# A change to a kernel

A Trainium2 kernel in Tile for eight cores. Each change is traced through the code before it is run; then its result is given, and at the end why.

## The inputs

From the reference program:

~~~python
D_MODEL = 1024
BATCH = 1
SEQ = 512
DEPTH = 2
GRID_W = 64
N_MEM = 256
HEAD_DIM = 64
NA_HEADS = 6
NA_KH = 8
NA_KW = 16
DIL_PAIRS = ((128, 1), (512, 4), (2048, 16))
DIL_HEADS_PER_GROUP = 2
DIL_HEADS = 6
MEM_HEADS = 4
D_A = 384
D_B = 384
D_B_OUT = 128
D_M = 256
N_BRANCH = 3
D_IN = 3 * D_A + 3 * D_B + D_M + N_BRANCH * D_MODEL
D_FF = 2816
CONV_W = 3
Q_BLOCK = 128
RMS_EPS = 1e-6
NEG_INF = -1e30
kernel_name = 'hybrid_na_dilated_mem_encoder'
_drawn_inputs = setup_float32
def setup_float32(seed: int = 0) -> dict:
    key = jax.random.key(0)
    ks = jax.random.split(key, 20)
    f32 = jnp.float32
    def nrm(k, shape, scale):
        return jax.random.normal(k, shape, f32) * scale
    def gain(k, shape):
        return 1.0 + 0.05 * jax.random.normal(k, shape, f32)
    return {
        'x': nrm(ks[0], (BATCH, SEQ, D_MODEL), 1.0),
        'mem': nrm(ks[1], (BATCH, N_MEM, D_MODEL), 1.0),
        'mem_norm_g': gain(ks[2], (D_MODEL,)),
        'g_pre_mix': gain(ks[3], (DEPTH, D_MODEL)),
        'w_in': nrm(ks[4], (DEPTH, D_MODEL, D_IN), D_MODEL ** -0.5),
        'rpb_na': nrm(ks[5], (DEPTH, NA_HEADS, 2 * NA_KH - 1, 2 * NA_KW - 1), 0.5),
        'w_mem_kv': nrm(ks[6], (DEPTH, D_MODEL, 2 * D_M), D_MODEL ** -0.5),
        'b_gate': nrm(ks[7], (DEPTH, N_BRANCH, D_MODEL), 0.1),
        'w_br_a': nrm(ks[8], (DEPTH, D_A, D_MODEL), D_A ** -0.5),
        'w_br_b': nrm(ks[9], (DEPTH, D_B_OUT, D_MODEL), D_B_OUT ** -0.5),
        'w_br_m': nrm(ks[10], (DEPTH, D_M, D_MODEL), D_M ** -0.5),
        'w_out': nrm(ks[11], (DEPTH, D_MODEL, D_MODEL), D_MODEL ** -0.5),
        'g_post_mix': gain(ks[12], (DEPTH, D_MODEL)),
        'g_pre_ffn': gain(ks[13], (DEPTH, D_MODEL)),
        'w_up': nrm(ks[14], (DEPTH, D_MODEL, 2 * D_FF), D_MODEL ** -0.5),
        'conv_w': nrm(ks[15], (DEPTH, CONV_W, 2 * D_FF), CONV_W ** -0.5),
        'conv_b': nrm(ks[16], (DEPTH, 2 * D_FF), 0.02),
        'w_down': nrm(ks[17], (DEPTH, D_FF, D_MODEL), D_FF ** -0.5),
        'g_post_ffn': gain(ks[18], (DEPTH, D_MODEL)),
    }
def setup_float32(seed=0):
    import zlib
    import numpy as np
    out = dict(_drawn_inputs(seed))
    spreads = {}
    factors = {}
    for name, (base, spread) in spreads.items():
        noise = np.random.default_rng([zlib.crc32(name.encode()), seed]).standard_normal(out[name].shape)
        drawn = base * np.exp(spread * noise) if base else spread * noise
        out[name] = __import__('jax').numpy.asarray(drawn.astype(out[name].dtype))
    for name, factor in factors.items():
        out[name] = (out[name] * factor).astype(out[name].dtype)
    return out
def setup_inputs():
    return {k: jnp.asarray(v).astype(jnp.bfloat16) for k, v in setup_float32(0).items()}
~~~

## The kernel

This version passes the check below. Parts that the changes do not touch are left out, as marked.

~~~python
import ml_dtypes
import numpy as np
import concourse.bass as bass
from concourse import mybir
BF = mybir.dt.bfloat16
F32 = mybir.dt.float32
ACTF = mybir.ActivationFunctionType
ALU = mybir.AluOpType
D = 1024
S = 512
EPS = 1e-6
NEG = -1e30
# ... lines 13 to 15 left out
LNEXP = "natural_log_exp_and_others"
EXPTANH = "exp_and_others"
GELU = "gelu_apprx_tanh_and_others"
def input_shard_spec():
    return {"x": (None, ("core_a", "core_b", "hbm"), None)}
def _tables():
    p = np.arange(128)
    a = (p // 64)[:, None, None]
    cq = (p % 64)[:, None, None]
    dr = np.arange(15)[None, :, None]
    ck = np.arange(64)[None, None, :]
    v = (64 * (dr - 7 - a) + ck - cq).astype(np.float32)
    dist = np.abs(v)
    mask = np.zeros((8, 128, 15, 64), np.float32)
    cs = np.clip(cq - 8, 0, 48)
    na = np.where((ck >= cs) & (ck < cs + 16), 0.0, NEG) + np.zeros_like(v)
    mask[0:3] = na
    for g, dil in enumerate((1, 4, 16)):
        ok = (dist <= 64 * dil) & (np.mod(dist, dil) == 0)
        mask[3 + g] = np.where(ok, 0.0, NEG)
    pc = np.zeros((8, 128, 8), np.float32)
    pc[0:6, :, 0] = 1.0
    pc[6:8, :, 1] = 1.0
    for g in range(3):
        for h in range(2):
            pc[3 + g, :, 2 + h] = -(2.0 ** (-8.0 * (2 * g + h + 1) / 6.0))
    pc[0:3, :, 4] = 1.0
    em = np.zeros((8, 2, 128), np.float32)
    for r in range(8):
        em[r, r // 4, (r % 2) * 64:(r % 2) * 64 + 64] = 1.0
    bf = ml_dtypes.bfloat16
    return mask.reshape(8 * 128, 960).astype(bf), pc.reshape(8 * 128, 8), em.reshape(8, 256).astype(bf)
def kernel(tc, ins, outs):
    nc = tc.nc
    mask_np, pc_np, em_np = _tables()
    mask_d = nc.inline_tensor(mask_np, name="masktab")
    pc_d = nc.inline_tensor(pc_np, name="pctab")
    em_d = nc.inline_tensor(em_np, name="emtab")
    id_d = nc.inline_tensor(np.eye(128).astype(ml_dtypes.bfloat16), name="idtab")
    from contextlib import ExitStack
    with ExitStack() as es:
        wp = es.enter_context(tc.sbuf_pool(name="wp", bufs=1))
# ... lines 58 to 70 stand in the diff
        def behind(ins, before, why):
            tc.add_manual_dep(ins.ins, before.ins.name, mybir.DependencyInfo(mybir.DependencyClass.NoSync, mybir.DependencyReason.DATA), reason=why)
        loads = []
        def ld(out, in_):
            d = nc.sync.dma_start(out=out, in_=in_)
            if loads:
                behind(d, loads[-1], "load order")
            loads.append(d)
            return d
        def act(*args, **kw):
            a = nc.scalar.activation(*args, **kw)
            if tables:
                behind(a, tables[-1], "table")
            acts.append(a)
        def table(name):
            t = nc.scalar.preload_act_table_set(name)
            for a in acts:
                behind(t, a, "table")
            if tables and not acts:
                behind(t, tables[-1], "table")
            acts.clear()
            tables.append(t)
        v3 = lambda t: t.rearrange("p (k t) -> p k t", t=64)
        table(LNEXP)
        x_sb = cp.tile([64, D], BF, name="x_sb")
        ld(x_sb[:], ins["x"][0, :, :])
        idb = cp.tile([128, 128], BF, name="idb")
        nc.scalar.dma_start(out=idb[:], in_=id_d[:, :])
        vec1 = cp.tile([128, 128], BF, name="vec1")
        nc.gpsimd.memset(vec1[:], 0.0)
        vrows = {"g_pre_mix": 0, "g_post_mix": 16, "g_pre_ffn": 32, "g_post_ffn": 48, "mem_norm_g": 64}
        nc.scalar.dma_start(out=vec1[0:16, :], in_=ins["g_pre_mix"][:, :].rearrange("l (k c) -> (l k) c", c=128))
        pid = nc.sync.partition_id()
# ... lines 104 to 109 stand in the diff
        def load_qkv(l, after=None):
            t = wp.tile([128, 3, 8, 128], BF, name="wqkv")
            if after is not None:
                after(t[0:1, 0, 0, 0:1])
            for i in range(3):
                ld(t[:, i, :, :], ins["w_in"][l, :, bass.ds(qcol + i * 384, 128)].rearrange("(k p) c -> p k c", p=128))
            wqkv[l] = t
        def load_gates(l):
            t = wp.tile([128, 8, 384], BF, name="wg")
            ld(t[:], ins["w_in"][l, :, bass.ds(pid * 384 + 2560, 384)].rearrange("(k p) c -> p k c", p=128))
            wg[l] = t
        def load_mid(l, after):
            t = wp.tile([128, 6, D], BF, name="wbr")
            after(t[0:1, 0, 0:1])
            ld(t[:, 0:3, :], ins["w_br_a"][l, :, :].rearrange("(k p) c -> p k c", p=128))
            ld(t[:, 3, :], ins["w_br_b"][l, :, :])
            ld(t[:, 4:6, :], ins["w_br_m"][l, :, :].rearrange("(k p) c -> p k c", p=128))
            wbr[l] = t
            t = wp.tile([128, 8, D], BF, name="wout")
            for j in range(4):
                ld(t[:, 2 * j:2 * j + 2, :], ins["w_out"][l, 256 * j:256 * j + 256, :].rearrange("(k p) c -> p k c", p=128))
            wout[l] = t
        def load_ffn(l, after):
            t = wp.tile([128, 2, 8, FC], BF, name="wup")
            after(t[0:1, 0, 0, 0:1])
            for half in range(2):
                ld(t[:, half, :, :], ins["w_up"][l, :, bass.ds(pid * FC + half * FF, FC)].rearrange("(k p) c -> p k c", p=128))
            wup[l] = t
            t = wp.tile([128, 3, D], BF, name="wdn")
            for j in range(3):
# ... lines 140 to 171 stand in the diff
        nc.vector.memset(ones[:], 1.0)
        vi = wp.tile([128, 960], mybir.dt.int32, name="wup")
        nc.gpsimd.iota(vi[:], [[1, 960]], base=-448, channel_multiplier=-1)
        def gexpand(ncols, rows, name, src):
            t = cp.tile([128, ncols, 64], BF, name=name)
            nc.vector.tensor_copy(t[:], src[:, rows:rows + ncols].unsqueeze(2).to_broadcast([128, ncols, 64]))
            return t
        gps = ttile()
        nc.tensor.transpose(gps[:, 0:16], vec1[0:16, :], idb[0:16, 0:16])
        gx = {}
# ... lines 182 to 187 stand in the diff
                h = a2.tile([128, KC * 64], BF, name="h")
                make_h(c, h)
                hs.append(h)
                ev.append(ap.tile([128, KC, 512], BF, name=f"ev{c}"))
            with tc.collective(replica_groups=GROUPS, shared_outs=[e[:] for e in ev], sems=2) as cc:
                incs = [cc.remote_dma_broadcast_einops(ev[c][:], v3(hs[c][:]), remote_sem=cc.sems[c], repeat="R p k t -> S p k (R t)") for c in range(2)]
# ... lines 194 to 200 stand in the diff
        act(junk[:], x_sb[:], ACTF.Square, accum_out=sx[:])
        act(sx[:], sx[:], ACTF.Ln, bias=eps[0:64, :], scale=1.0 / D)
        act(sx[:], sx[:], ACTF.Exp, scale=-0.5)
        xs = cp.tile([64, D], BF, name="xs")
        nc.vector.tensor_scalar(xs[:], x_sb[:], sx[:], None, op0=ALU.mult)
        xps = ttile()
        for k in range(8):
            nc.tensor.transpose(xps[:, k * 64:(k + 1) * 64], xs[:, k * 128:(k + 1) * 128], idb[0:64, 0:64])
# ... lines 209 to 217 stand in the diff
        cb = ins["conv_b"][:, :].rearrange("l (h c) -> (l h) c", h=2)
        for k in range(3):
# ... lines 220 to 239 stand in the diff
        for a in range(2):
            mj = cp.tile([128, D], BF, name="mj")
            act(mj[:], mem_sb[:, a, :], ACTF.Square, accum_out=ms[:, a:a + 1])
        act(ms[:], ms[:], ACTF.Ln, bias=eps[:], scale=1.0 / D)
        act(ms[:], ms[:], ACTF.Exp, scale=-0.5)
        mgp = ttile()
        nc.tensor.transpose(mgp[:, 0:128], vec1[:], idb[:])
        mgv = cp.tile([128, 8], F32, name="mgv")
        nc.vector.tensor_copy(mgv[:], mgp[:, 64:72])
        for a in range(2):
            nc.vector.tensor_scalar(mn[:, a, :], mem_sb[:, a, :], ms[:, a:a + 1], None, op0=ALU.mult)
            mp = ttile()
            for k in range(8):
                nc.tensor.transpose(mp[:, k * 128:(k + 1) * 128], mn[:, a, k * 128:(k + 1) * 128], idb[:])
            nc.vector.tensor_tensor(memT[:, :, a * 128:(a + 1) * 128], mp[:].rearrange("p (k t) -> p k t", t=128),
                                    mgv[:].unsqueeze(2).to_broadcast([128, 8, 128]), op=ALU.mult)
        kTm, vm = {}, {}
        def mem_kv(l):
            kTm[l] = cp.tile([128, 2, 256], BF, name="kTm")
            ps = ptile(pt)
            for k in range(8):
                nc.tensor.matmul(ps[:, 0:256], lhsT=wmkv[l][:, 0, k, :], rhs=memT[:, k, :], start=(k == 0), stop=(k == 7))
            nc.vector.tensor_scalar(kTm[l][:], ps[:, 0:256].unsqueeze(1).to_broadcast([128, 2, 256]), pc[:, 1:2], None, op0=ALU.mult)
            vm[l] = cp.tile([128, 2, 256], BF, name="vm")
            ps = ptile(pt)
            for a in range(2):
                for k in range(8):
                    nc.tensor.matmul(ps[:, a * 128:(a + 1) * 128], lhsT=memT[:, k, a * 128:(a + 1) * 128], rhs=wmkv[l][:, 1, k, :], start=(k == 0), stop=(k == 7))
            nc.vector.tensor_scalar(vm[l][:], ps[:, 0:256].unsqueeze(1).to_broadcast([128, 2, 256]), pc[:, 1:2], None, op0=ALU.mult)
        bias = cp.tile([128, 2, 960], F32, name="bias")
        alb = cp.tile([128, 2, 960], F32, name="alb")
        dist = wp.tile([128, 960], F32, name="wdn")
        nc.vector.scalar_tensor_tensor(dist[:], vi[:], -1.0, vi[:], op0=ALU.mult, op1=ALU.max)
        def make_bias(l):
            for h in range(2):
# ... lines 275 to 281 stand in the diff
        vec = cp.tile([128, 128], F32, name="vec")
        nc.vector.tensor_copy(vec[:], vps[:, 0:128])
        hb = cp.tile([128, 6], F32, name="hb")
        nc.vector.tensor_scalar(hb[:], vec[:, 72:78], 0.5, None, op0=ALU.mult)
        load_mid(0, lambda r: nc.gpsimd.tensor_copy(r, vec[0:1, 0:1]))
        for nm in ("g_post_mix", "g_pre_ffn", "g_post_ffn"):
# ... lines 288 to 336 stand in the diff
            for c in range(2):
# ... lines 338 to 356 stand in the diff
            def scores(t):
                out = []
                for h in range(2):
                    hp = slice(64 * h, 64 * h + 64)
                    ps = ptile(pm)
                    nc.tensor.matmul(ps[:], lhsT=qT[hp, t * 128:(t + 1) * 128], rhs=kT[hp, :], start=True, stop=True)
# ... lines 363 to 411 stand in the diff
            with tc.collective(replica_groups=GROUPS, shared_outs=[gr[:], mr[:], orv[:]], sems=3) as cc:
                i1 = cc.remote_dma_broadcast_einops(mr[:], mds[:].rearrange("p (s t) -> p s t", t=64), remote_sem=cc.sems[1], rearrange="R p S f -> S p R f")
                i2 = cc.remote_dma_broadcast_einops(orv[:], oT[:].rearrange("p (s t) -> p s t", t=64), remote_sem=cc.sems[2], rearrange="R p S f -> S p R f")
                i0 = cc.remote_dma_broadcast_einops(gr[:].rearrange("p r j t -> p r (j t)"), gs[:].rearrange("p r j t -> p r (j t)"), remote_sem=cc.sems[0], rearrange="R p S f -> S p R f")
                cc.wait_inc(cc.sems[1], i1, acquire=[mr[:]])
# ... lines 417 to 423 stand in the diff
                nc.tensor.matmul(mdp[:, i * 192:(i + 1) * 192], lhsT=emb[:, i * 128:(i + 1) * 128], rhs=mr[:, 3:6, :], start=True, stop=True)
            mdv = ap.tile([128, 384], F32, name="mdv")
            nc.vector.tensor_copy(mdv[:], mdp[:, 0:384])
            mm = lambda g: mdv[:, 64 * g:64 * g + 64]
            mx = ap.tile([128, 64], F32, name="mx")
            nc.vector.tensor_tensor(mx[:], mm(0), mm(1), op=ALU.max)
            nc.vector.tensor_tensor(mx[:], mx[:], mm(2), op=ALU.max)
            ew = ap.tile([128, 3, 64], F32, name="ew")
            nc.vector.tensor_tensor(ew[:], v3(mdv[:, 0:192]), bc(mx, 3), op=ALU.subtract)
            act(ew[:], ew[:], ACTF.Exp)
            table(LNEXP)
            nc.vector.tensor_tensor(ew[:], ew[:], v3(mdv[:, 192:384]), op=ALU.mult)
            sw = ap.tile([128, 64], F32, name="sw")
            nc.vector.tensor_tensor(sw[:], ew[:, 0, :], ew[:, 1, :], op=ALU.add)
            nc.vector.tensor_tensor(sw[:], sw[:], ew[:, 2, :], op=ALU.add)
            nc.vector.reciprocal(sw[:], sw[:])
            ob = ap.tile([128, 3, 64], F32, name="ob")
            nc.vector.tensor_tensor(ob[:], ew[:], orv[:, 3:6, :], op=ALU.mult)
            nc.vector.tensor_tensor(ob[:, 0, :], ob[:, 0, :], ob[:, 1, :], op=ALU.add)
            nc.vector.tensor_tensor(ob[:, 0, :], ob[:, 0, :], ob[:, 2, :], op=ALU.add)
            od = ap.tile([128, 64], BF, name="od")
            nc.vector.tensor_tensor(od[:], ob[:, 0, :], sw[:], op=ALU.mult)
            srcs = {0: [(k, orv[:, k, :]) for k in range(3)], 2: [(4, orv[:, 6, :]), (5, orv[:, 7, :])], 1: [(3, od[:])]}
            mg = ap.tile([128, 512], BF, name="mg")
            brp = {b: ptile(pm) for b in (0, 2, 1)}
            for c in range(2):
                cs = slice(c * 256, (c + 1) * 256)
                parts = []
                for b in (0, 2, 1):
                    ks = srcs[b]
                    ps = brp[b]
                    for i, (kt, r) in enumerate(ks):
                        for n in range(4 * c, 4 * c + 4):
                            nc.tensor.matmul(ps[:, n * 64:(n + 1) * 64], lhsT=wbr[l][:, kt, n * 128:(n + 1) * 128], rhs=r,
                                             start=(c == 0 and i == 0 and n == 0), stop=(i == len(ks) - 1), skip_group_check=True)
                    g = gr[:].rearrange("p r j t -> p (r j) t")[:, 8 * b + 4 * c:8 * b + 4 * c + 4, :]
                    m = ap.tile([128, 256], BF, name=f"m{b}{c}")
                    nc.vector.tensor_tensor(v3(m[:]), v3(ps[:, cs]), g, op=ALU.mult)
# ... lines 462 to 477 stand in the diff
            fs = []
            for j in range(3):
                n = 128 if j < 2 else 96
                us = []
                pss = [ptile(pm) for _ in range(2)]
                for c, half in ((0, 0), (0, 1), (1, 0), (1, 1)) if j == 0 else ((0, 0), (1, 0), (0, 1), (1, 1)):
                    if True:
                        for k in range(c * KC, (c + 1) * KC):
                            nc.tensor.matmul(pss[half][0:n, :], lhsT=wup[l][:, half, k, j * 128:j * 128 + n], rhs=hx(k), start=(k == 0), stop=(k == 7))
                for half in range(2):
                    ps = pss[half]
                    wc = [78 + 12 * j + (l * 3 + tap) * 2 + half for tap in range(3)]
                    bcol = 114 + 4 * j + l * 2 + half
                    u = a2.tile([128, 512], F32, name=f"u{half}")
                    act(u[0:n, :], ps[0:n, :], ACTF.Identity, bias=vec[0:n, bcol:bcol + 1], scale=vec[0:n, wc[1]:wc[1] + 1])
                    nc.vector.scalar_tensor_tensor(u[0:n, 1:512], ps[0:n, 0:511], vec[0:n, wc[0]:wc[0] + 1], u[0:n, 1:512], op0=ALU.mult, op1=ALU.add)
                    nc.vector.scalar_tensor_tensor(u[0:n, 0:511], ps[0:n, 1:512], vec[0:n, wc[2]:wc[2] + 1], u[0:n, 0:511], op0=ALU.mult, op1=ALU.add)
                    us.append(u)
                ga = a2.tile([128, 512], BF, name="ga")
                act(ga[0:n, :], us[0][0:n, :], ACTF.Gelu_apprx_tanh)
                f = ap.tile([128, 512], BF, name=f"f{j}")
                nc.vector.tensor_tensor(f[0:n, :], ga[0:n, :], us[1][0:n, :], op=ALU.mult)
                fs.append(f)
            table(LNEXP)
            if l == 0:
                mem_kv(1)
                make_bias(1)
            dps = [None] * 8
            def down(m, js):
# ... lines 507 to 513 stand in the diff
            pa = [ap.tile([128, 8, 2, 64], BF, name=f"pa{c}") for c in range(4)]
            with tc.collective(replica_groups=GROUPS, shared_outs=[r[:] for r in rv], sems=4) as cc:
                incs = []
                for m in range(8):
                    c, i = m // 2, m % 2
                    if m >= 6:
                        dps[m] = ptile(pm)
                        down(m, (0, 1))
                    down(m, (2,))
                    src = v3(dps[m][:])
                    if i == 0:
                        nc.vector.tensor_copy(pa[c][:, :, i, :], src)
                    else:
                        act(pa[c][:, :, i, :], src, ACTF.Copy)
# ... lines 528 to 542 stand in the diff
            ps = ttile()
            for k in range(2):
                nc.tensor.transpose(ps[0:64, k * 128:(k + 1) * 128], xo[:, (q * 2 + k) * 64:(q * 2 + k + 1) * 64], idb[:])
            o = ap.tile([64, 256], BF, name=f"ow{q}")
            if q % 2:
                act(o[:], ps[0:64, 0:256], ACTF.Copy)
            else:
                nc.vector.tensor_copy(o[:], ps[0:64, 0:256])
            ow.append(o)
        with tc.collective(replica_groups=GROUPS, shared_outs=[o[:] for o in oall], sems=4) as cc:
            incs = [cc.remote_dma_broadcast_einops(oall[q][:], ow[q][:], remote_sem=cc.sems[q], repeat="R p f -> S p R f") for q in range(4)]
            for q in range(4):
                cc.wait_inc(cc.sems[q], incs[q], acquire=[oall[q][:]])
        for q in range(4):
            ld(outs[0][0, :, q * 256:(q + 1) * 256].rearrange("(r t) d -> t r d", t=64), oall[q][:])
~~~

## The check

Each version is built for the chip and then run in the instruction-level simulator with its race detector on. The run must end, and the outputs must be finite and agree with the reference within bounds. A version can fail by a data race, a semaphore race, a deadlock, NaN or inf, wrong values, a read of memory that it has not written, or a refusal by the build. The simulator fills memory that was never written with NaN and refuses most reads of bytes that still belong to an earlier tile. Tile gives a tile its slot at its first write; tiles of one tag take their slots in the order in which the code first writes them, while other ready work may be reordered; a deadlock over slots is found when the kernel is built.

## Change 1, to the kernel above

~~~diff
--- before.py
+++ after.py
@@ -58,13 +58,15 @@
         cp = es.enter_context(tc.sbuf_pool(name="cp", bufs=1))
         ap = es.enter_context(tc.sbuf_pool(name="ap", bufs=1))
         a2 = es.enter_context(tc.sbuf_pool(name="a2", bufs=2))
+        a4 = es.enter_context(tc.sbuf_pool(name="a4", bufs=4))
         a3 = es.enter_context(tc.sbuf_pool(name="a3", bufs=3))
         dp = es.enter_context(tc.tile_pool(name="dp", bufs=1, space=bass.MemoryType.DRAM))
         pm = es.enter_context(tc.psum_pool(name="pm", bufs=4))
         pt = es.enter_context(tc.psum_pool(name="pt", bufs=2))
-        pv = es.enter_context(tc.psum_pool(name="pv", bufs=2))
+        pv = es.enter_context(tc.psum_pool(name="pv", bufs=1))
+        pg = es.enter_context(tc.psum_pool(name="pg", bufs=1))
         def ptile(pool):
-            return pool.tile([128, 512], F32, name={id(pm): "pmt", id(pt): "ptp", id(pv): "pvt"}[id(pool)])
+            return pool.tile([128, 512], F32, name={id(pm): "pmt", id(pt): "ptp", id(pv): "pvt", id(pg): "pgt"}[id(pool)])
         def ttile():
             return ptile(pt)[:].bitcast(BF)
         acts, tables = [], []
@@ -104,6 +106,20 @@
         third = (pid * 11) // 32
         qcol = pid * 128 + third * 768
         last = (pid + 1) // 8
+        L = 64 + 930 * 2 + 64
+        zb = cp.tile([64, 64], BF, name="zb")
+        nc.gpsimd.memset(zb[:], 0.0)
+        scr = dp.tile([64, L], BF, name="scr")
+        h0 = (pid % 3) * 2
+        ld(scr[:, 0:64], zb[:])
+        def load_rpb(l):
+            src = ins["rpb_na"][l, bass.ds(h0, 2), :, :].rearrange("h a b -> (h a b)").unsqueeze(0).to_broadcast([64, 930])
+            ld(scr[:, 64 + 930 * l:64 + 930 * (l + 1)], src)
+            if l == 1:
+                ld(scr[:, L - 64:L], zb[:])
+            else:
+                ld(scr[:, 994:1058], zb[:])
+        load_rpb(0)
         mem_sb = cp.tile([128, 2, D], BF, name="mem_sb")
         ld(mem_sb[:], ins["mem"][0, :, :].rearrange("(a p) d -> p a d", p=128))
         wqkv, wg, wup, wbr, wout, wmkv, wdn = {}, {}, {}, {}, {}, {}, {}
@@ -140,32 +156,23 @@
                 n = 128 if j < 2 else 96
                 ld(t[0:n, j, :], ins["w_down"][l, bass.ds(pid * FC + 128 * j, n), :])
             wdn[l] = t
-        def load_mkv(l, after):
+        def load_mkv(l, after=None):
             t = wp.tile([128, 2, 8, 128], BF, name="wmkv")
-            after(t[0:1, 0, 0, 0:1])
+            if after is not None:
+                after(t[0:1, 0, 0, 0:1])
             for i in range(2):
                 ld(t[:, i, :, :], ins["w_mem_kv"][l, :, bass.ds(last * 128 + i * 256, 128)].rearrange("(k p) c -> p k c", p=128))
             wmkv[l] = t
         load_qkv(0)
-        L = 64 + 930 * 2 + 64
-        zb = cp.tile([64, 64], BF, name="zb")
-        nc.gpsimd.memset(zb[:], 0.0)
-        scr = dp.tile([64, L], BF, name="scr")
-        h0 = (pid % 3) * 2
-        ld(scr[:, 0:64], zb[:])
-        ld(scr[:, L - 64:L], zb[:])
-        for l in range(2):
-            src = ins["rpb_na"][l, bass.ds(h0, 2), :, :].rearrange("h a b -> (h a b)").unsqueeze(0).to_broadcast([64, 930])
-            ld(scr[:, 64 + 930 * l:64 + 930 * (l + 1)], src)
         base = scr[:, :]
         rp = cp.tile([128, 2, 15, 64], BF, name="rp")
         nc.gpsimd.memset(rp[:], 0.0)
         def load_rp(l):
             for h in range(2):
                 off = 64 + 930 * l + 465 * h + 15
-                skew = bass.AP(tensor=base.tensor, offset=base.offset + off, ap=[[L - 1, 64], [31, 15], [1, 64]])
-                ld(rp[0:64, h, :, :], skew)
-            ld(rp[64:128, :, 1:15, :], rp[0:64, :, 0:14, :])
+                for a in range(2):
+                    skew = bass.AP(tensor=base.tensor, offset=base.offset + off, ap=[[L - 1, 64], [31, 15 - a], [1, 64]])
+                    ld(rp[64 * a:64 * a + 64, h, a:15, :], skew)
         eps = cp.tile([128, 1], F32, name="eps")
         nc.vector.memset(eps[:], EPS)
         ones = cp.tile([128, 128], BF, name="ones")
@@ -182,6 +189,10 @@
         for l in range(2):
             gx["g_pre_mix", l] = gexpand(8, 8 * l, f"gpm{l}", gps)
         KC = 4
+        def warm(n, rhs):
+            ps = ptile(pt)
+            for _ in range(n):
+                nc.tensor.matmul(ps[:, 0:rhs.shape[1]], lhsT=idb[:], rhs=rhs, start=True, stop=True, skip_group_check=True)
         def gather(make_h):
             ev, hs = [], []
             for c in range(2):
@@ -194,7 +205,8 @@
                 for c in range(2):
                     cc.wait_inc(cc.sems[c], incs[c], acquire=[ev[c][:]])
             def after(region):
-                nc.gpsimd.tensor_copy(region, ev[1][0:1, KC - 1, 0:1])
+                behind(nc.gpsimd.tensor_copy(region, hs[1][0:1, 0:1]), cc.triggers[-1], "load window")
+            warm(30, hs[0][:, 0:128])
             return (lambda k: ev[k // KC][:, k % KC, :]), after
         sx = cp.tile([64, 1], F32, name="sx")
         junk = cp.tile([64, D], BF, name="junk")
@@ -209,9 +221,13 @@
         def h_first(c, h):
             nc.vector.tensor_tensor(v3(h[:]), v3(xps[:, c * 256:(c + 1) * 256]), gx["g_pre_mix", 0][:, c * KC:(c + 1) * KC, :], op=ALU.mult)
         hx, after = gather(h_first)
+        pc = cp.tile([128, 8], F32, name="pc")
+        after(pc[0:1, 0:1])
+        ld(pc[:], pc_d[bass.ds(pid * 128, 128), :])
+        load_rp(0)
         for nm in ("g_post_mix", "g_pre_ffn", "g_post_ffn"):
             ld(vec1[vrows[nm]:vrows[nm] + 16, :], ins[nm][:, :].rearrange("l (k c) -> (l k) c", c=128))
-        nc.scalar.dma_start(out=vec1[64:72, :], in_=ins["mem_norm_g"][:].rearrange("(k c) -> k c", c=128))
+        ld(vec1[64:72, :], ins["mem_norm_g"][:].rearrange("(k c) -> k c", c=128))
         for l in range(2):
             ld(vec1[72 + 3 * l:75 + 3 * l, :], ins["b_gate"][l, :, :].rearrange("b d -> (b d)")[bass.ds(pid * 384, 384)].rearrange("(k c) -> k c", c=128))
         cw = ins["conv_w"][:, :, :].rearrange("l t (h c) -> (l t h) c", h=2)
@@ -220,20 +236,20 @@
             n = 128 if k < 2 else 96
             ld(vec1[78 + 12 * k:90 + 12 * k, 0:n], cw[:, bass.ds(pid * FC + 128 * k, n)])
             ld(vec1[114 + 4 * k:118 + 4 * k, 0:n], cb[:, bass.ds(pid * FC + 128 * k, n)])
+        mask = cp.tile([128, 960], BF, name="mask")
+        ld(mask[:], mask_d[bass.ds(pid * 128, 128), :])
+        load_mkv(0)
+        load_gates(0)
         emb = cp.tile([8, 256], BF, name="emb")
         ld(emb[:], em_d[:, :])
-        mask = cp.tile([128, 960], BF, name="mask")
-        ld(mask[:], mask_d[bass.ds(pid * 128, 128), :])
-        pc = cp.tile([128, 8], F32, name="pc")
-        ld(pc[:], pc_d[bass.ds(pid * 128, 128), :])
-        load_mkv(0, after)
-        load_rp(0)
-        load_gates(0)
         xT = cp.tile([128, 512], F32, name="xT")
         xps2 = ttile()
         for k in range(8):
             nc.tensor.transpose(xps2[:, k * 64:(k + 1) * 64], x_sb[:, k * 128:(k + 1) * 128], idb[0:64, 0:64])
         nc.vector.tensor_copy(xT[:], xps2[:, 0:512])
+        xg = ap.tile([128, 512], BF, name="xg")
+        twos = cp.tile([128, 128], BF, name="twos")
+        nc.vector.memset(twos[:], 2.0)
         memT = cp.tile([128, 8, 256], BF, name="memT")
         mn = cp.tile([128, 2, D], BF, name="mn")
         ms = cp.tile([128, 2], F32, name="ms")
@@ -275,7 +291,6 @@
                 if l == 0:
                     nc.vector.scalar_tensor_tensor(alb[:, h, :], dist[:], pc[:, 2 + h:3 + h], mask[:], op0=ALU.mult, op1=ALU.add)
                 nc.vector.scalar_tensor_tensor(bias[:, h, :], rp[:, h, :, :].rearrange("p a b -> p (a b)"), pc[:, 4:5], alb[:, h, :], op0=ALU.mult, op1=ALU.add)
-        mem_kv(0)
         make_bias(0)
         vps = ttile()
         nc.tensor.transpose(vps[:, 0:128], vec1[:], idb[:])
@@ -288,49 +303,91 @@
             for l in range(2):
                 gx[nm, l] = cp.tile([128, 8, 64], BF, name=f"{nm}{l}")
                 nc.gpsimd.tensor_copy(gx[nm, l][:], vec[:, vrows[nm] + 8 * l:vrows[nm] + 8 * l + 8].unsqueeze(2).to_broadcast([128, 8, 64]))
-        def rstd(sqs):
-            ss = ptile(pv)
-            blocks = [(q, i) for q in sqs for i in range(q.shape[1] // 64)]
-            for n, (q, i) in enumerate(blocks):
-                nc.tensor.matmul(ss[:, 0:64], lhsT=ones[:], rhs=q[:, i * 64:(i + 1) * 64], start=(n == 0), stop=(n == len(blocks) - 1))
+        def bc(t, n):
+            return t[:].unsqueeze(1).to_broadcast([128, n, 64])
+        def col_sum(pool, lhsT, blocks):
+            ss = ptile(pool)
+            parts = [(q, i) for q in blocks for i in range(q.shape[1] // 64)]
+            for n, (q, i) in enumerate(parts):
+                nc.tensor.matmul(ss[:, 0:64], lhsT=lhsT[:], rhs=q[:, i * 64:(i + 1) * 64], start=(n == 0), stop=(n == len(parts) - 1))
+            return ss[:, 0:64]
+        def rstd(ss):
             ln = a2.tile([128, 64], F32, name="ln")
-            act(ln[:], ss[:, 0:64], ACTF.Ln, bias=eps[:], scale=1.0 / D)
+            act(ln[:], ss, ACTF.Ln, bias=eps[:], scale=1.0 / D)
             rs = a2.tile([128, 64], F32, name="rs")
             act(rs[:], ln[:], ACTF.Exp, scale=-0.5)
             return rs
-        def bc(t, n):
-            return t[:].unsqueeze(1).to_broadcast([128, n, 64])
-        def postnorm(y, nm, l, nch, out=None):
-            w = 512 // nch
-            sqs = []
+        flat = lambda t: t[:].rearrange("p k t -> p (k t)")
+        def norms(ys, post, pre):
+            w = 512 // len(ys)
             yg = ap.tile([128, 512], BF, name="yg")
-            for c in range(nch):
+            u = ap.tile([128, 512], BF, name="u")
+            sq1, sq2, xy = [], [], []
+            for c, y in enumerate(ys):
                 s = slice(c * w, (c + 1) * w)
-                sq = ap.tile([128, w], BF, name=f"sq{nch}_{c}")
-                act(sq[:], y[:, s], ACTF.Square)
-                sqs.append(sq)
-                nc.vector.tensor_tensor(yg[:, s], y[:, s], gx[nm, l][:].rearrange("p k t -> p (k t)")[:, s], op=ALU.mult)
-            rs = rstd(sqs)
-            out = xT if out is None else out
-            t = ap.tile([128, 512], BF, name="t")
+                sq = ap.tile([128, w], BF, name=f"sq{w}_{c}")
+                act(sq[:], y, ACTF.Square)
+                sq1.append(sq)
+                nc.vector.tensor_tensor(yg[:, s], y, flat(gx[post])[:, s], op=ALU.mult)
+                sq = ap.tile([128, w], BF, name=f"sg{w}_{c}")
+                act(sq[:], yg[:, s], ACTF.Square)
+                sq2.append(sq)
+                q = ap.tile([128, w], BF, name=f"xy{w}_{c}")
+                nc.vector.tensor_tensor(q[:], xT[:, s], yg[:, s], op=ALU.mult)
+                xy.append(q)
+            rs = rstd(col_sum(pv, ones, sq1))
+            sc, sb = col_sum(pm, ones, sq2), col_sum(pg, twos, xy)
+            warm(24, yg[:, 384:512])
             for c in range(2):
                 s = slice(c * 256, (c + 1) * 256)
-                nc.vector.tensor_tensor(v3(t[:, s]), v3(yg[:, s]), bc(rs, 4), op=ALU.mult)
-                nc.vector.tensor_tensor(out[:, s], xT[:, s], t[:, s], op=ALU.add)
-        def prenorm(nm, l):
-            sqs = []
-            xg = ap.tile([128, 512], BF, name="xg")
+                nc.vector.tensor_tensor(u[:, s], yg[:, s], flat(gx[pre])[:, s], op=ALU.mult)
+            ss = cp.tile([128, 64], F32, name="sxx")
+            p1 = a2.tile([128, 64], F32, name="p1")
+            nc.vector.tensor_tensor(p1[:], sc, rs[:], op=ALU.mult)
+            nc.vector.tensor_tensor(p1[:], p1[:], sb, op=ALU.add)
+            nc.vector.tensor_tensor(p1[:], p1[:], rs[:], op=ALU.mult)
+            nc.vector.tensor_tensor(ss[:], p1[:], sxx[0][:], op=ALU.add)
+            nc.vector.tensor_scalar(ss[:], ss[:], 0.0, None, op0=ALU.max)
+            sxx[0] = ss
+            rs2 = rstd(ss[:])
             for c in range(2):
                 s = slice(c * 256, (c + 1) * 256)
-                sq = a2.tile([128, 256], BF, name="sqx")
-                act(sq[:], xT[:, s], ACTF.Square)
+                nc.vector.tensor_tensor(v3(u[:, s]), v3(u[:, s]), bc(rs, 4), op=ALU.mult)
+                nc.vector.tensor_tensor(u[:, s], u[:, s], xg[:, s], op=ALU.add)
+            make_h = lambda c, h: nc.vector.tensor_tensor(v3(h[:]), v3(u[:, c * 256:(c + 1) * 256]), bc(rs2, 4), op=ALU.mult)
+            def update(nxt):
+                t = ap.tile([128, 512], BF, name="t")
+                nc.gpsimd.tensor_tensor(v3(t[:]), v3(yg[:]), bc(rs, 8), op=ALU.mult)
+                nc.gpsimd.tensor_tensor(xT[:], xT[:], t[:], op=ALU.add)
+                if nxt is not None:
+                    nc.gpsimd.tensor_tensor(xg[:], xT[:], flat(gx[nxt]), op=ALU.mult)
+            return make_h, update
+        def last_norm(ys, post, out):
+            w = 512 // len(ys)
+            yg = ap.tile([128, 512], BF, name="yg")
+            sqs = []
+            for c, y in enumerate(ys):
+                s = slice(c * w, (c + 1) * w)
+                sq = ap.tile([128, w], BF, name=f"sq{w}_{c}")
+                act(sq[:], y, ACTF.Square)
                 sqs.append(sq)
-                nc.gpsimd.tensor_tensor(xg[:, s], xT[:, s], gx[nm, l][:].rearrange("p k t -> p (k t)")[:, s], op=ALU.mult)
-            rs = rstd(sqs)
-            return lambda c, h: nc.vector.tensor_tensor(v3(h[:]), v3(xg[:, c * 256:(c + 1) * 256]), bc(rs, 4), op=ALU.mult)
+                nc.vector.tensor_tensor(yg[:, s], y, flat(gx[post])[:, s], op=ALU.mult)
+            rs = rstd(col_sum(pv, ones, sqs))
+            t = ap.tile([128, 512], BF, name="t")
+            for c in range(4):
+                s = slice(c * 128, (c + 1) * 128)
+                nc.vector.tensor_tensor(v3(t[:, s]), v3(yg[:, s]), bc(rs, 2), op=ALU.mult)
+                nc.vector.tensor_tensor(out[:, s], xT[:, s], t[:, s], op=ALU.add)
+        nc.gpsimd.tensor_tensor(xg[:], xT[:], flat(gx["g_pre_ffn", 0]), op=ALU.mult)
+        sqx = ap.tile([128, 512], BF, name="yg")
+        act(sqx[:], xT[:], ACTF.Square)
+        sx0 = cp.tile([128, 64], F32, name="sxx")
+        nc.vector.tensor_copy(sx0[:], col_sum(pv, ones, [sqx]))
+        sxx = [sx0]
         for l in range(2):
             if l == 1:
-                hx, after = gather(prenorm("g_pre_mix", 1))
+                hx, after = gather(make_h)
+                update(("g_pre_ffn", 1))
                 load_mid(1, after)
             table(EXPTANH)
             ps_q, ps_k, ps_v = ptile(pm), ptile(pm), ptile(pm)
@@ -338,19 +395,21 @@
                 for i, ps in ((0, ps_q), (1, ps_k)):
                     for k in range(c * KC, (c + 1) * KC):
                         nc.tensor.matmul(ps[:], lhsT=wqkv[l][:, i, k, :], rhs=hx(k), start=(k == 0), stop=(k == 7))
+            if l == 0:
+                mem_kv(0)
             qT = ap.tile([128, 512], BF, name="qT")
             act(qT[:], ps_q[:], ACTF.Copy, scale=0.125)
             kT = ap.tile([128, 512], BF, name="kT")
             nc.vector.scalar_tensor_tensor(kT[:], ps_k[:], pc[:, 0:1], kTm[l][:].rearrange("p a b -> p (a b)"), op0=ALU.mult, op1=ALU.add)
-            for j in range(4):
-                for k in range(8):
-                    nc.tensor.matmul(ps_v[:, j * 128:(j + 1) * 128], lhsT=hx(k)[:, 128 * j:128 * j + 128], rhs=wqkv[l][:, 2, k, :], start=(k == 0), stop=(k == 7))
-            vS = ap.tile([128, 4, 128], BF, name="vS")
-            nc.vector.scalar_tensor_tensor(vS[:].rearrange("p a b -> p (a b)"), ps_v[:], pc[:, 0:1], vm[l][:].rearrange("p a b -> p (a b)"), op0=ALU.mult, op1=ALU.add)
+            def values(js):
+                for j in js:
+                    for k in range(8):
+                        nc.tensor.matmul(ps_v[:, j * 128:(j + 1) * 128], lhsT=hx(k)[:, 128 * j:128 * j + 128], rhs=wqkv[l][:, 2, k, :], start=(k == 0), stop=(k == 7))
             negm = ap.tile([128, 4, 2], F32, name="negm")
             den = ap.tile([128, 4, 2], F32, name="den")
             rden = ap.tile([128, 4, 2], F32, name="rden")
             o_ps = ptile(pv)
+            mds = ap.tile([8, 512], BF, name="mds")
             oT = ap.tile([128, 512], BF, name="oT")
             gs = ap.tile([128, 8, 3, 64], BF, name="gs")
             md = ap.tile([128, 4, 8], BF, name="md")
@@ -363,49 +422,74 @@
                     out.append(ps)
                 return out
             def gate_cols(j):
-                ps = ptile(pm)
+                ps = ptile(pg)
                 for k in range(8):
                     nc.tensor.matmul(ps[:], lhsT=wg[l][:, k, j * 128:(j + 1) * 128], rhs=hx(k), start=(k == 0), stop=(k == 7))
                 ge = a2.tile([128, 512], F32, name="ge")
                 act(ge[:], ps[:], ACTF.Tanh, bias=hb[:, 3 * l + j:3 * l + j + 1], scale=0.5)
                 nc.gpsimd.tensor_scalar(gs[:, :, j, :], v3(ge[:]), 0.5, 0.5, op0=ALU.mult, op1=ALU.add)
-            sc_ps = scores(0)
-            for t in range(4):
-                cur = sc_ps
+            def softmax(t, sps):
                 prs = []
                 for h in range(2):
                     sc = a3.tile([128, 512], F32, name="sc")
                     b0 = (7 - 2 * t) * 64
-                    nc.vector.tensor_tensor_reduce(sc[:], cur[h][:], bias[:, h, b0:b0 + 512], scale=-1.0, scalar=3.0e38, op0=ALU.add, op1=ALU.min, accum_out=negm[:, t, h:h + 1])
-                    pr = a3.tile([128, 512], BF, name="pr")
+                    nc.vector.tensor_tensor_reduce(sc[:], sps[h][:], bias[:, h, b0:b0 + 512], scale=-1.0, scalar=3.0e38, op0=ALU.add, op1=ALU.min, accum_out=negm[:, t, h:h + 1])
+                    pr = a4.tile([128, 512], BF, name="pr")
                     act(pr[:], sc[:], ACTF.Exp, bias=negm[:, t, h:h + 1], scale=-1.0, accum_out=den[:, t, h:h + 1])
                     nc.vector.reciprocal(rden[:, t, h:h + 1], den[:, t, h:h + 1])
-                    nc.vector.tensor_scalar(pr[:], pr[:], rden[:, t, h:h + 1], None, op0=ALU.mult)
+                    (nc.gpsimd if t < 3 else nc.vector).tensor_scalar(pr[:], pr[:], rden[:, t, h:h + 1], None, op0=ALU.mult)
                     prs.append(pr)
-                if t < 3:
-                    sc_ps = scores(t + 1)
+                return prs
+            def turn(prs):
+                out = []
                 for h in range(2):
-                    hp = slice(64 * h, 64 * h + 64)
                     pp = ttile()
                     for k in range(4):
                         nc.tensor.transpose(pp[:, k * 128:(k + 1) * 128], prs[h][:, k * 128:(k + 1) * 128], idb[:])
-                    pT = a3.tile([128, 512], BF, name="pT")
+                    pT = a4.tile([128, 512], BF, name="pT")
                     nc.vector.tensor_copy(pT[:], pp[:, 0:512])
+                    out.append(pT)
+                return out
+            def apply(t, pTs):
+                for h in range(2):
+                    hp = slice(64 * h, 64 * h + 64)
                     for k in range(4):
-                        nc.tensor.matmul(o_ps[hp, t * 128:(t + 1) * 128], lhsT=vS[:, k, hp], rhs=pT[:, k * 128:(k + 1) * 128], start=(k == 0), stop=(k == 3), skip_group_check=True)
-            for i, (src, sgn) in enumerate(((negm, -1.0), (den, 1.0))):
-                hi = md[:, :, 4 * i:4 * i + 2]
-                nc.vector.tensor_scalar(hi, src[:], sgn, None, op0=ALU.mult)
-                nc.vector.scalar_tensor_tensor(md[:, :, 4 * i + 2:4 * i + 4], src[:], sgn, hi, op0=ALU.mult, op1=ALU.subtract)
-            mp = ttile()
-            for t in range(4):
-                nc.tensor.transpose(mp[0:8, t * 128:(t + 1) * 128], md[:, t, :], idb[:])
-            mds = ap.tile([8, 512], BF, name="mds")
-            act(mds[:], mp[0:8, 0:512], ACTF.Copy)
-            for c in range(2):
-                nc.vector.tensor_copy(oT[:, c * 256:(c + 1) * 256], o_ps[:, c * 256:(c + 1) * 256])
-            for j in range(3):
-                gate_cols(j)
+                        nc.tensor.matmul(o_ps[hp, t * 128:(t + 1) * 128], lhsT=vS[:, k, hp], rhs=pTs[h][:, k * 128:(k + 1) * 128], start=(k == 0), stop=(k == 3), skip_group_check=True)
+            def stats():
+                for i, (src, sgn) in enumerate(((negm, -1.0), (den, 1.0))):
+                    hi = md[:, :, 4 * i:4 * i + 2]
+                    nc.gpsimd.tensor_scalar(hi, src[:], sgn, None, op0=ALU.mult)
+                    nc.vector.scalar_tensor_tensor(md[:, :, 4 * i + 2:4 * i + 4], src[:], sgn, hi, op0=ALU.mult, op1=ALU.subtract)
+                mp = ttile()
+                for t in range(4):
+                    nc.tensor.transpose(mp[0:8, t * 128:(t + 1) * 128], md[:, t, :], idb[:])
+                act(mds[:], mp[0:8, 0:512], ACTF.Copy)
+            values((0, 1))
+            s0 = scores(0)
+            p0 = softmax(0, s0)
+            values((2, 3))
+            vS = ap.tile([128, 4, 128], BF, name="vS")
+            nc.vector.scalar_tensor_tensor(vS[:].rearrange("p a b -> p (a b)"), ps_v[:], pc[:, 0:1], vm[l][:].rearrange("p a b -> p (a b)"), op0=ALU.mult, op1=ALU.add)
+            s1 = scores(1)
+            p1_ = softmax(1, s1)
+            gate_cols(0)
+            t0 = turn(p0)
+            s2 = scores(2)
+            p2 = softmax(2, s2)
+            apply(0, t0)
+            t1 = turn(p1_)
+            s3 = scores(3)
+            p3 = softmax(3, s3)
+            apply(1, t1)
+            gate_cols(1)
+            t2 = turn(p2)
+            apply(2, t2)
+            nc.vector.tensor_copy(oT[:, 0:256], o_ps[:, 0:256])
+            t3 = turn(p3)
+            stats()
+            apply(3, t3)
+            nc.vector.tensor_copy(oT[:, 256:512], o_ps[:, 256:512])
+            gate_cols(2)
             gr = ap.tile([128, 8, 3, 64], BF, name="gr")
             mr = ap.tile([8, 8, 64], BF, name="mr")
             orv = ap.tile([128, 8, 64], BF, name="orv")
@@ -417,7 +501,7 @@
                 cc.wait_inc(cc.sems[2], i2, acquire=[orv[:]])
                 cc.wait_inc(cc.sems[0], i0, acquire=[gr[:]])
             def after_o(region):
-                nc.gpsimd.tensor_copy(region, gr[0:1, 7, 2, 0:1])
+                behind(nc.gpsimd.tensor_copy(region, gs[0:1, 7, 2, 0:1]), cc.triggers[-1], "load window")
             load_ffn(l, after_o)
             mdp = ptile(pv)
             for i in range(2):
@@ -462,16 +546,19 @@
                     parts.append(m)
                 nc.vector.tensor_tensor(mg[:, cs], parts[0][:], parts[1][:], op=ALU.add)
                 nc.vector.tensor_tensor(mg[:, cs], mg[:, cs], parts[2][:], op=ALU.add)
-            y = ptile(pm)
-            for k in range(8):
-                for n in range(8):
-                    nc.tensor.matmul(y[:, n * 64:(n + 1) * 64], lhsT=wout[l][:, k, n * 128:(n + 1) * 128], rhs=mg[:, k * 64:(k + 1) * 64],
-                                     start=(k == 0 and n == 0), stop=(k == 7), skip_group_check=True)
-            postnorm(y[:], "g_post_mix", l, 2)
-            hx, after = gather(prenorm("g_pre_ffn", l))
+            ys = [ptile(pm), ptile(pt)]
+            for ks, ns in ((range(4), range(8)), (range(4, 8), range(4)), (range(4, 8), range(4, 8))):
+                for k in ks:
+                    for n in ns:
+                        nc.tensor.matmul(ys[n // 4][:, n % 4 * 64:(n % 4 + 1) * 64], lhsT=wout[l][:, k, n * 128:(n + 1) * 128], rhs=mg[:, k * 64:(k + 1) * 64],
+                                         start=(k == 0 and n % 4 == 0), stop=(k == 7), skip_group_check=True)
+            make_h, update = norms([y[:, 0:256] for y in ys], ("g_post_mix", l), ("g_pre_ffn", l))
+            hx, after = gather(make_h)
+            update(("g_pre_mix", 1) if l == 0 else None)
             table(GELU)
             if l == 0:
                 load_mkv(1, after)
+                load_rpb(1)
                 load_rp(1)
                 load_qkv(1)
                 load_gates(1)
@@ -507,7 +594,7 @@
                 for j in js:
                     n = 128 if j < 2 else 96
                     nc.tensor.matmul(dps[m][:], lhsT=wdn[l][0:n, j, m * 128:(m + 1) * 128], rhs=fs[j][0:n, :], start=(j == 0), stop=(j == 2))
-            for m, pool in enumerate((pt, pt, pv, pv, pm, pm)):
+            for m, pool in enumerate((pt, pt, pv, pg, pm, pm)):
                 dps[m] = ptile(pool)
                 down(m, (0, 1))
             rv = [ap.tile([128, 8, 128], BF, name=f"rv{c}") for c in range(4)]
@@ -528,15 +615,16 @@
                         incs.append(cc.remote_dma_broadcast_einops(rv[c][:], pa[c][:].rearrange("p s n t -> p s (n t)"), remote_sem=cc.sems[c], rearrange="R p S f -> S p R f"))
                 for c in range(4):
                     cc.wait_inc(cc.sems[c], incs[c], acquire=[rv[c][:]])
-            y = ptile(pv)
+            ys = [ptile(pt), ptile(pt)]
             for c in range(4):
                 for r in range(8):
-                    nc.tensor.matmul(y[:, c * 128:(c + 1) * 128], lhsT=idb[:], rhs=rv[c][:, r, :], start=(r == 0), stop=(r == 7), skip_group_check=True)
+                    nc.tensor.matmul(ys[c // 2][:, c % 2 * 128:(c % 2 + 1) * 128], lhsT=idb[:], rhs=rv[c][:, r, :], start=(r == 0), stop=(r == 7), skip_group_check=True)
+            yb = [ys[c // 2][:, c % 2 * 128:(c % 2 + 1) * 128] for c in range(4)]
             if l == 0:
-                postnorm(y[:], "g_post_ffn", l, 4)
+                make_h, update = norms(yb, ("g_post_ffn", 0), ("g_pre_mix", 1))
             else:
                 xo = ap.tile([128, 512], BF, name="xo")
-                postnorm(y[:], "g_post_ffn", l, 4, out=xo)
+                last_norm(yb, ("g_post_ffn", 1), xo)
         oall = [wp.tile([64, 8, 256], BF, name=nm) for nm in ("wout", "wbr", "wup", "wg")]
         ow = []
         for q in range(4):
~~~

### Trace

**Step 1. Hunks in order.**
- Pools: new `a4` (bufs=4); `pv` drops to 1 bank and `pg` (1 bank) is added, with tag `pgt`.
- `scr`, `zb`, `h0` move earlier; `load_rpb(l)` fills `scr` per layer, padding columns 994:1058 or L-64:L.
- `load_mkv` gets an optional `after`; `load_rp` reads both 64-partition halves of `rp` from `scr`.
- `warm` writes unread `ptp` tiles; `after` reads `hs[1]` behind `cc.triggers[-1]`.
- `pc`, `mask`, `emb`, `load_mkv(0)` are reordered; `xg` and `twos` are new.
- `mem_kv(0)` moves into the layer loop.
- `postnorm`/`prenorm` become `norms`, `last_norm`, `col_sum`, with new tags `u`, `sg*`, `xy*`, `p1`, `sxx`.
- Attention is split into `values`, `softmax`, `turn`, `apply`, `stats`; gates use `pg`.
- `after_o` reads `gs`; `y` becomes two tiles `ys`; one `dps` uses `pg`.

**Step 2. Banks.** 4 (`pm`) + 2 (`pt`) + 1 + 1 = 8, each `[128, 512]` F32 = 2 KiB. All eight banks are used, none beyond.

**Step 3. `scr` reads.** Is every element read by the skew written? L = 64 + 1860 + 64 = 1988. For l=0, row p reads from column 79 + 465h - p: the lowest is 79 - 63 = 16. The highest is h=1, p=0: 544 + 434 + 63 = 1041. Columns 0:64, 64:994 and 994:1058 are written by `load_rpb(0)`. For l=1 the lowest is 1009 - 63 = 946 (layer 0 data) and the highest 1971, below 1988. The half `a=1` reads 14 rows into `a:15`, matching the removed shift copy. `load_rpb(1)` rewrites 994:1058 after the layer 0 reads; both go through the same DRAM tile, so Tile orders that write after the reads.

**Step 4. `pc` and the load markers.** `after(pc[0:1, 0:1])` writes one element from `hs[1]`, then `ld(pc[:], ...)` overwrites the whole tile before `mem_kv` or `make_bias` reads it. `hs[1]` is written by `make_h` before that. What `cc.triggers` holds is not printed, so nothing is concluded from it.

**Step 5. SBUF space.** Growth is several KiB, so the sum in bytes per partition is taken, with FC = 352:
- `wp`: 6144 + 6144 + 12288 + 16384 + 11264 + 6144 + 4096 = 62464.
- `cp`: 56512 with 32-byte padding, `bias` and `alb` 15360 of it.
- `ap`: 62240, of which `ev` 8192, `rv` 8192, `pa` 8192, `sq/sg/xy` 6144.
- `a2`: 16896; `a3`: 6144; `a4`: 8192.

The total is 212448. The Trainium skill's SBUF page leaves about 208 KiB of 224 after the descriptor scratch. It fits, by about 400 bytes, provided FC is 352 (its line is left out).

**Step 6. Attention slots.** `ps_q`, `ps_k`, `ps_v` and the first score tile fill `pmt`; the second score tile needs `ps_q`, whose last reader `act(qT[:], ps_q[:], ...)` comes earlier. Every later `pmt` tile likewise follows the last reader of the tile it replaces. The `pvt` sequence is `o_ps`, `mdp`, `col_sum`, `dps[2]`, and each is read out before the next first write. `pr` lives from `softmax(t)` to `turn`: `p0` and `p1_` occupy four slots, and `t0 = turn(p0)` precedes `softmax(2, s2)`. The last, `p3`, follows `t1 = turn(p1_)`. No cycle there.

**Step 7. `ys` accumulation.** At k=0, n=0 starts bank `ys[0]` and n=4 starts `ys[1]`; n=1..3 and 5..7 find cleared bits and overwrite. k=1..3 add, and the last pieces end at k=7. Each bank receives exactly one clear, as the PSUM rule in the Trainium skill wants.

**Step 8. Operands in `norms`.** `p1 = sc * rs` has one PSUM input, and `p1 + sb` again one, within the VectorE limit. The GpSimd operations in `update` and `stats` touch only SBUF (`yg`, `rs`, `t`, `xT`, `gx`, `xg`, `negm`, `den`, `md`). Legal. The algebra also holds: rs²·Σyg² + rs·2Σ(x·yg) + Σx² is the sum of squares of the updated x.

**Step 9. The running sum `sxx`.** Before the loop: `sx0 = cp.tile([128, 64], F32, name="sxx")`, first written by `nc.vector.tensor_copy(sx0[:], col_sum(...))`, then `sxx = [sx0]`. `cp` is opened with `bufs=1`. In `norms`: `ss = cp.tile([128, 64], F32, name="sxx")`. Does a reused name share the slot? The kernel relies on that elsewhere: `vi` takes `name="wup"`, `dist` takes `name="wdn"`, and `kTm` is remade per layer. So tag `sxx` has one slot, holding `sx0`.

When is `ss` first written? The four operations in order write `p1`, `p1`, `p1`, then `nc.vector.tensor_tensor(ss[:], p1[:], sxx[0][:], op=ALU.add)`. That one instruction is the first write of the new tile and also a read of the old one, because `sxx[0] = ss` is assigned only two lines later.

**Step 10. Following the slot.** At the first trip (l=0, post-mix), `ss` needs the only `sxx` slot at that add. The slot comes free when `sx0` is released, and the release depends on all accessors of `sx0`. Those are the copy before the loop and this add. The add therefore waits for a release that waits for the add. No reordering of other work helps, as the cycle contains only one instruction and its own release. The second call (l=0, post-ffn) and third (l=1, post-mix) would repeat it.

Could another pool absorb this? `p1` sits in `a2` with two slots and updates in place, so it is unaffected. `xT` and `xg` are also updated in place. Only `sxx` makes a fresh tile from its predecessor in a single-slot tag.

**Step 11. Weighing.** Scratch reads, PSUM banks, accumulation starts, operand rules and the space sum close on printed lines, the space narrowly. The `sxx` cycle is certain on every schedule and is met when slots are assigned, at build, before any value is computed. The forecast is a deadlock over the `sxx` slot.

Verdict before the run: it deadlocks (chance of passing: 4 in 100).

### Result

The version deadlocked.

~~~text
concourse.bass_interp.DeadlockException: Deadlock detected!
Tile sxx_895 (needed by I-900, InstTensorTensor from kernel.py::349) is waiting for a slot of tag 'sxx' (without tag= or offset=, a tile's tag is its name) of pool 'cp' (bufs=1); all of that tag's slots are held by sxx_338.
If the tiles on a line above must be live at the same time, raise bufs= for their tag or give some of them another tag.
Core 0, ins I-901, InstTensorScalarPtr from kernel.py::350 deadlocked waiting for instruction I-900, InstTensorTensor from kernel.py::349 to complete in instruction I-901
Core 0, ins I-903, InstActivation from kernel.py::83 deadlocked waiting for instruction I-901, InstTensorScalarPtr from kernel.py::350 to complete in instruction I-903
Core 0, ins I-905, InstActivation from kernel.py::83 deadlocked waiting for instruction I-903, InstActivation from kernel.py::83 to complete in instruction I-905
Core 0, ins I-911, InstTensorTensor from kernel.py::357 deadlocked waiting for instruction I-905, InstActivation from kernel.py::83 to complete in instruction I-911
Core 0, ins I-914, InstTensorTensor from kernel.py::357 deadlocked waiting for instruction I-905, InstActivation from kernel.py::83 to complete in instruction I-914
Core 0, ins I-914, InstTensorTensor from kernel.py::357 deadlocked waiting for instruction I-911, InstTensorTensor from kernel.py::357 to start in instruction I-914
Core 0, ins I-918, InstRemoteDMABroadcastHostgenTriggerAnt from kernel.py::204 deadlocked waiting for instruction I-911, InstTensorTensor from kernel.py::357 to complete in instruction I-918
Core 0, ins I-919, InstRemoteDMABroadcastHostgenTriggerAnt from kernel.py::204 deadlocked waiting for instruction I-914, InstTensorTensor from kernel.py::357 to complete in instruction I-919
Core 0, ins I-919, InstRemoteDMABroadcastHostgenTriggerAnt from kernel.py::204 deadlocked waiting for instruction I-918, InstRemoteDMABroadcastHostgenTriggerAnt from kernel.py::204 to start in instruction I-919
[cut]
~~~

## Trying a fix

Steps 9 and 10 found this: `sxx_895` is `ss`, `sxx_338` is `sx0`, and I-900 at line 349 is the add that first writes one and reads the other with bufs=1. Updating the existing tile in place supplies the sum without a second slot, sparing the scarce SBUF.

~~~diff
--- before.py
+++ after.py
@@ -342,5 +342,5 @@
                 s = slice(c * 256, (c + 1) * 256)
                 nc.vector.tensor_tensor(u[:, s], yg[:, s], flat(gx[pre])[:, s], op=ALU.mult)
-            ss = cp.tile([128, 64], F32, name="sxx")
+            ss = sxx[0]
             p1 = a2.tile([128, 64], F32, name="p1")
             nc.vector.tensor_tensor(p1[:], sc, rs[:], op=ALU.mult)
~~~

The add becomes an elementwise in-place update of `sx0`, so no release is needed and all three calls of `norms` share one tile. Tile orders each add after the earlier `rstd` read. Space does not grow, leaving step 5's margin. The remaining risk is a fault hidden until now, in the load markers behind `cc.triggers[-1]` or in the values; the recounted PSUM and `a4` slots show no cycle. Chance of passing: 80 in 100.

The patched version passed the check.

The pass confirms that one updated tile cures the fault, and it shows no second fault, in the load markers or in the values; the patched version was not run on a chip. The patch gives up only the separate old sum, which nothing reads after the add, and keeps the rest of the change. Other hunks were not tested alone. No other printed place shows the slip.

## Why change 1 failed

The rule is slot assignment at first write, given with the check: a tile whose first write reads the earlier tile of its tag needs a second slot or another tag; with one slot, the earlier tile can be overwritten in place where nothing reads the old value after that write, or its last read can come in an instruction before that first write. Before the change these lines needed neither, since there was no carried sum: `prenorm` squared `xT` afresh each time.

On a chip. The build stops while the instructions are being ordered, so no program exists and nothing reaches a chip.

The trace in hindsight. The forecast was right, and by the real cause. Step 10 decided it, on step 9's finding.

Step 6 is false in one count: "The `pvt` sequence is `o_ps`, `mdp`, `col_sum`, `dps[2]`". Another `col_sum(pv, ...)` precedes the loop, and one follows `dps[2]` in each layer, from `norms` or `last_norm`. No cycle arises from them. Step 3 credits `load_rpb(0)` with columns 0:64; `ld(scr[:, 0:64], zb[:])`, outside that function, writes them, so the reads are still covered. Step 1 is loose in calling `xg` new: the earlier `prenorm` already made a tile of that name in `ap`, and the change only moves it before the loop and carries it from norm to norm.

Step 5's total recounts to 212448; it assumed FC = 352, whose line is left out. The patched version allocates nothing more, so by that count about 400 bytes stay free. Step 4 left `cc.triggers` open because its contents are not printed. The patched version keeps the scratch, bank and load-order changes and passed with them together, so the check found no fault in them.

To carry over. When a change turns a recomputed value into a carried one, look at the first write of the new tile. If that same instruction, or a later one that depends on it, reads the old tile of the same tag, give the tag a second slot or the new tile another tag, or, where nothing reads the old value after that write, update the old tile in place. If the last read of the old tile comes in an earlier instruction, one slot is enough.
